# A change to a kernel

A Trainium2 kernel in raw Bass. Each change is traced through the code before it is run; then its result is given, and at the end why.

## The inputs

From the reference program:

~~~python
D_MODEL = 1024
BATCH = 1
SEQ = 512
DEPTH = 1
DEC_BATCH = 8
DEC_SEQ = 4
PAST_LEN = 2048
PAGE_SIZE = 128
N_META = 16
MLA_HEADS = 8
QK_NOPE = 64
QK_ROPE = 32
V_DIM = 64
Q_RANK = 256
KV_RANK = 128
ROPE_THETA = 10000.0
Q_BLOCK = 128
SM_SCALE = (QK_NOPE + QK_ROPE) ** -0.5
ML_HEADS = 4
ML_DH = 128
ML_W = ML_HEADS * ML_DH
CHUNK = 64
MLA_W = MLA_HEADS * V_DIM
MIX_W = MLA_W + ML_W
O_CQ = 0
O_CKV = O_CQ + Q_RANK
O_KR = O_CKV + KV_RANK
O_MQ = O_KR + QK_ROPE
O_MK = O_MQ + ML_W
O_MV = O_MK + ML_W
O_MO = O_MV + ML_W
O_G = O_MO + ML_W
IN_W = O_G + 2 * ML_HEADS
PEER_HEADS = 8
N_KEYS = 128
N_EXPERTS = N_KEYS * N_KEYS
PEER_DQ = 256
PEER_TOPK = 16
PEER_BLOCK = 256
DN_ALPHA = (2.0 * DEPTH) ** 0.25
DN_BETA = (8.0 * DEPTH) ** -0.25
EPS = 1e-5
kernel_name = "hymba_mla_mlstm_peer_step"
~~~

The reference program's inputs, by name, type and shape:

~~~text
x_prompt: float32 [1, 512, 1024]
x_sample: float32 [8, 4, 1024]
cache_ckv: float32 [1, 160, 128, 128]
cache_kpe: float32 [1, 160, 128, 32]
page_table: int32 [8, 16]
state_C: float32 [1, 8, 4, 128, 128]
state_n: float32 [1, 8, 4, 128]
state_m: float32 [1, 8, 4]
meta_tokens: float32 [16, 1024]
ln_in_g: float32 [1024]
ln_in_b: float32 [1024]
w_in: float32 [1, 1024, 2472]
b_gates: float32 [1, 8]
q_norm_g: float32 [1, 256]
w_qb: float32 [1, 256, 768]
kv_norm_g: float32 [1, 128]
w_kvb: float32 [1, 128, 1024]
mh_norm_g: float32 [1, 512]
w_o: float32 [1, 1024, 1024]
ln1_g: float32 [1, 1024]
ln1_b: float32 [1, 1024]
w_pq: float32 [1, 1024, 2048]
sub_keys: float32 [1, 8, 2, 128, 128]
expert_u: float32 [1, 16384, 1024]
expert_v: float32 [1, 16384, 1024]
ln2_g: float32 [1, 1024]
ln2_b: float32 [1, 1024]
~~~

## The kernel

This version passes the check below. Parts that the changes do not touch are left out, as marked.

~~~python
from contextlib import ExitStack
import concourse.bass as bass
from concourse import mybir
ALU = mybir.AluOpType
ACT = mybir.ActivationFunctionType
F32 = mybir.dt.float32
F32R = mybir.dt.float32r
I32 = mybir.dt.int32
U32 = mybir.dt.uint32
AX = mybir.AxisListType.X
D = 1024
KD = D // 128
NS = 32
SB, SS = 8, 4
# ... lines 15 to 17 left out
R = (80, 128, 96, 128, 128)
T = (0, 80, 208, 304, 432)
TI = len(R)
ST = 2
# ... lines 22 to 24 left out
GW = (208, 352)
# ... lines 26 to 28 left out
MH, DH = 4, 128
# ... lines 30 to 32 left out
PH, NK, TOPK = 8, 128, 16
ALPHA = float(2.0 ** 0.25)
BIG = 1e30
SLOTS = PH * TOPK
# ... lines 37 to 39 left out
CH = 32
NCH = GW[1] // CH
FSETS = (NF, SLOTS)
RING = 6
CHUNKS = 11
# ... lines 45 to 55 stand in the diff
              smask=SB * NS, lsel=NS, selb=SB, lastb=SB, pmask=1, part=1, part32=1, cos=TI * 16, sin=TI * 16)
VECS = dict(qg=QR, kvg=KVR, mhg=MH * DH, bg=2 * MH, m0=MH)
def offsets(table, at=0):
# ... lines 59 to 65 left out
HID = 5864
LNV = HID + TI * D
FB = LNV + 2 * D
HTA = FB + 7168
HTB = HTA + KD * GW[0]
TT0 = HTB + KD * GW[1]
# ... lines 72 to 78 left out
XB = ZK0 + 3 * 3 * 512
PQ0 = XB + 2 * KD * 512
# ... lines 81 to 85 left out
def build(nc, x, consts, vecs, lnin, ln1, ln2, wts, w_qb, w_uk, w_uv, sub_keys,
          eu, ev, ur, vr, cache, kpet, pages, ct0, nt0,
          o_y, o_ckv, o_kpe, o_c, o_n, o_m, o_cs, o_ns):
    with ExitStack() as ctx:
        lo = ctx.enter_context(nc.sbuf_tensor("lo", [128, BODY], F32))
# ... lines 91 to 96 stand in the diff
        hi = whole.enter_context(nc.sbuf_tensor("hi", [128, TOP - BODY], F32))
        whole.close()
        def view(off, *dims, rows=128, r0=0):
            n = 1
            for d in dims:
                n *= d
            assert off + n <= BODY or off >= BODY, (off, n)
            a = lo[r0:r0 + rows, off:off + n] if off < BODY else hi[r0:r0 + rows, off - BODY:off - BODY + n]
            if len(dims) == 1:
                return a
            if len(dims) == 2:
                return a.rearrange("p (a b) -> p a b", a=dims[0])
            if len(dims) == 3:
                return a.rearrange("p (a b c) -> p a b c", a=dims[0], b=dims[1])
            return a.rearrange("p (a b c d) -> p a b c d", a=dims[0], b=dims[1], c=dims[2])
        def const(name, *dims, rows=128):
            off, n = (CO | VO)[name]
            return view(off, *(dims or (n,)), rows=rows)
# ... lines 115 to 134 left out
        lf, cum, cs = small(TI, MH), small(TI, MH), small(TI, MH)
        mmab = small(TI, 2, MH)
# ... lines 137 to 139 left out
        emm, am, nm = small(TI, MH), small(TI, MH), small(TI, MH)
# ... lines 141 to 144 left out
        cst = small(MH * DH + MH)
        nq, nqs = small(MH, SB, rows=NS), small(MH, rows=NS)
        wss, mlast, mrow = small(MH, rows=NS), small(MH, rows=NS), small(1, rows=NS)
        sR, wsb, aLb = small(MH, SB, rows=NS), small(MH, SB, rows=NS), small(MH * SB)
        nst, numT = small(MH, SB), small(MH, NS)
# ... lines 150 to 153 left out
        hid = view(HID, TI, D)
        lnv = view(LNV, 2, D)
        hT = [view(HTA, KD, GW[0]), view(HTB, KD, GW[1])]
# ... lines 157 to 202 left out
        ct = view(att[1].ct, MH * SB, DH)
# ... lines 204 to 232 left out
        ring = [view(FB + n * D, D) for n in range(RING)]
        FT = FB + RING * D
        idxs = view(FT, 2, SLOTS).bitcast(U32)
        gval, adot, hk = (view(FT + n * 2 * SLOTS, 2, SLOTS) for n in (1, 2, 3))
# ... lines 237 to 242 left out
        stage = [view(XB + n * NK * CH, NK, CH) for n in range(2)]
# ... lines 244 to 250 stand in the diff
        def rounded(name, at, *dims):
# ... lines 252 to 259 left out
        xh = rounded("xh", TT0, KD, GW[1])[:, :, :]
        xl = rounded("xl", TT0 + KD * GW[1], KD, GW[1])[:, :, :]
# ... lines 262 to 272 left out
        def as32(ap):
            return ap.bitcast(F32)
        s = {n: sem(n) for n in (
            "zeroed x0_in x1_in x_in ident_in consts_in ln_in ln1_in ln2_in w_in0 w_in1 uk_in qb_in ct_in sk_in "
            "dve_step act_step var_ready std_ready ln_done ht_ps ht_done z_ps z_done ssq_ready rms_std tok_done tt_ps tt_done "
# ... lines 278 to 296 stand in the diff
        def grp(i):
            return int(i >= ST)
# ... lines 299 to 313 left out
        def bc(ap, axis, n):
            return ap.unsqueeze(axis).broadcast_to(list(ap.shape[:axis]) + [n] + list(ap.shape[axis:]))
        block = ctx.enter_context(nc.Block())
        @block.sync
        def _(sp):
# ... lines 319 to 336 left out
                    sp.dma_start(o_ckv[tile(i), :], z0[0:R[i], i, QR:QR + KVR]).then_inc(s["out_tok"], 16)
                    sp.dma_start(o_kpe[tile(i), :], z0[0:R[i], i, QR + KVR:QR + KVR + ROPE]).then_inc(s["out_tok"], 16)
# ... lines 339 to 356 left out
            sp.wait_ge(s["ln_done"], TI)
# ... lines 358 to 364 stand in the diff
                chunk(n)
                if n == 7:
                    sp.wait_ge(s["ht_ps"], TI + 1)
                    sp.dma_start(hid[NF:128, 0, :], hid[0:NF, 0, :]).then_inc(s["dup_in"], 16)
            for n in range(13, 16):
                chunk(n)
            sp.wait_ge(s["tk_pick"], 2)
            sp.dma_start(wqb, w_qb).then_inc(s["qb_in"], 16)
            sp.dma_start(nst, nt0).then_inc(s["ct_in"], 16)
            def load_pages(b):
                with sp.Fori(0, PAGES // 8) as kq:
                    for r in range(4):
                        row = sp.value_load(pfirst[0:1, bass.ds(kq * 4 + (b * PAGES + r), 1)], min_val=0,
                                            max_val=cache.shape[0] - PAGE)
                        sp.dma_start(cach[b % 2][:, bass.ds(kq * 4 + r, 1), :].rearrange("p a c -> p (a c)"),
# ... lines 380 to 386 stand in the diff
            load_pages(1)
            for b in range(2, SB):
# ... lines 389 to 407 stand in the diff
            def load_u(pair, p):
                sp.dma_start(uraw[p].rearrange("p a d -> p (a d)"), eu[pair]).then_inc(u_in[p], 16)
            def load_v(pair, p):
                sp.dma_start(vraw[p].rearrange("p a d -> p (a d)"), ev[pair]).then_inc(v_in[p], 16)
# ... lines 412 to 447 stand in the diff
            sp.wait_ge(s["f_done"], 2 * sum(FSETS))
            sp.wait_ge(s["y_ps"], NK)
            sp.dma_start(ring[0][0:NF, :], hid[NF:128, 0, :]).then_inc(s["acc_in"], 16)
            for n, i in enumerate((1, 2, 3, 4)):
                sp.wait_ge(s["ln_done"], 2 * TI + n + 1)
                sp.dma_start(o_y[tile(i), :], hid[0:R[i], i, :]).then_inc(s["out_y"], 16)
# ... lines 454 to 457 left out
        def _(pe):
# ... lines 459 to 619 left out
                                 start=False, stop=True, tile_position=(0, 0)).then_inc(s["sm_s"], 1)
            def sm_turn(b):
                pe.wait_ge(s["sm_max"], b + 1)
                nc.tensor.transpose(ps[0:NS, 5, 128:256], smx, ident).then_inc(s["sm_mt"], 1)
            def sm_spread(b):
                pe.wait_ge(s["sm_dg"], b + 1)
                nc.tensor.matmul(ps[:, 5, 256:256 + NS], ones[0:NS, :], smd, start=True, stop=True).then_inc(s["sm_mb"], 1)
# ... lines 627 to 642 left out
                nc.tensor.transpose(ps[:, 7, 0:NS], smo, ident[0:NS, 0:NS]).then_inc(s["sm_t"], 1)
# ... lines 644 to 678 left out
            def old_states():
                pe.wait_ge(s["ct_in"], 32)
                for h in range(MH):
                    for b in range(SB):
                        nc.tensor.matmul(ps[:, 1, h * NS + 4 * b:h * NS + 4 * b + 4], ct[:, h * SB + b, :],
                                         mqT[1][:, h, 4 * b:4 * b + 4], start=True, stop=True)
                for h in range(MH):
# ... lines 686 to 705 stand in the diff
                last.then_inc(s["sst_ps"], 1)
                for b in range(SB):
                    pe.wait_ge(s["vwb_ready"], b + 1)
                    if b >= 2:
                        pe.wait_ge(s["sst_done"], b)
# ... lines 711 to 763 left out
            def expert_queries(g):
                pe.wait_ge(s["sk_in"], 16)
                for hp in range(2 * PH):
# ... lines 767 to 770 left out
                    if hp >= 4:
                        pe.wait_ge(s["pq_done"], b - 3)
                    for k in range(KD):
                        last = nc.tensor.matmul(ps[:, b % 4, 0:GW[g]], wring[:, n % 2, k, (hp % 4) * 128:(hp % 4 + 1) * 128],
                                                hT[g][:, k, :], start=(k == 0), stop=(k == KD - 1))
                    last.then_inc(s["pq_ps"], 1)
                    if hp >= 1:
# ... lines 778 to 784 stand in the diff
                    if i > ST:
                        pe.wait_ge(s["tr_done"], i - ST)
# ... lines 787 to 792 stand in the diff
                        if q >= 4:
                            pe.wait_ge(s["ev_done"], q - 3)
                        for u in range(4):
# ... lines 796 to 801 stand in the diff
                    pe.wait_ge(s["a_done"], n_free)
                for k in range(KD):
                    for a, b in ((uh, xh), (uh, xl), (ul, xh)):
                        last = nc.tensor.matmul(ps[:, 6 + p, 0:GW[1]], a[p][:, k * 128:(k + 1) * 128], b[:, k, :],
                                                start=(k == 0 and b is xh and a is uh), stop=(k == KD - 1 and a is ul))
                last.then_inc(s["s_ps"], 1)
            def down(p, n_h, first, final):
                pe.wait_ge(s["hl_done"], n_h)
                pe.wait_ge(s["vl_done"], n_h)
                for i in GROUPS[1]:
                    for a, b in ((hh, vh), (hh, vl), (hl, vh)):
                        for half in range(2):
                            last = nc.tensor.matmul(ps[0:R[i], 2 * slot(i) + half, :], a[p][:, local(i)],
                                                    b[p][:, half * 512:(half + 1) * 512],
# ... lines 816 to 826 stand in the diff
                if m + 1 < TI:
                    hidden_transposes(m + 1)
                projection(0, *(divmod(m, 2) if m < 8 else (4, m - 8)))
# ... lines 830 to 858 left out
            pe.wait_ge(s["sm_done"], SB)
# ... lines 860 to 863 left out
            mixed(1)
# ... lines 865 to 878 stand in the diff
            def step(ins):
# ... lines 880 to 882 left out
            def copy(out, in_):
                return nc.scalar.activation(out, in_, ACT.Copy)
# ... lines 885 to 1032 left out
            def softmax_exp(i, nh):
                act.wait_ge(s["tk_lin"], i + 1)
                nc.scalar.activation(ex[:, i % 2, 0:nh], cv2[i % 2][:, 0:nh], ACT.Exp).then_inc(s["tk_exp"], 1)
            def fetched_gelu(i):
                act.wait_ge(s["dots_done"], i + 1)
                n = FSETS[i]
                nc.scalar.activation(adot[:, i, 0:n], adot[:, i, 0:n], ACT.Gelu_apprx_tanh).then_inc(s["gg_done"], 1)
            def gates_copy(q):
                act.wait_ge(s["gm_ps"], q + 1)
                c, t = divmod(q, CH // 4)
                if t == 0 and c >= 2:
# ... lines 1044 to 1050 stand in the diff
                    if i > ST:
# ... lines 1052 to 1059 stand in the diff
                act.wait_ge(u_in[p[0]], n_in)
                if n_free is not None:
                    act.wait_ge(s["s_ps"], n_free)
                copy(uh[p[1]], uraw[p[0]][:, p[1], :]).then_inc(s["uh_done"], 1)
            def round_v(p, n_in, n_free):
                act.wait_ge(v_in[p[0]], n_in)
                if n_free is not None:
                    act.wait_ge(s["y_ps"], n_free)
                copy(vh[p[1]], vraw[p[0]][:, p[1], :]).then_inc(s["vh_done"], 1)
            def hidden_gelu(p, n_s, n_free):
                act.wait_ge(s["s_ps"], n_s)
                if n_free is not None:
                    act.wait_ge(s["hl_done"], n_free)
                nc.scalar.activation(ab[:, p, :], ps[:, 6 + p, 0:GW[1]], ACT.Gelu_apprx_tanh).then_inc(s["a_done"], 1)
            def round_hidden(p, n_hd, n_free):
                act.wait_ge(s["hd_done"], n_hd)
# ... lines 1076 to 1091 stand in the diff
                if i:
                    hidden_copies(i - 1)
# ... lines 1094 to 1119 left out
            forget_logs(1)
            attention(ST, TI - 1, samples=True)
# ... lines 1122 to 1150 stand in the diff
        def _(pool):
            nc.gpsimd.memset(view(V_END, HID - V_END), 0.0)
            nc.gpsimd.memset(view(Z0, TI * Z0W), 0.0).then_inc(s["zeroed"], 1)
            def fetch(n, table, i, k):
                if n >= RING:
                    pool.wait_ge(s["f_done"], n - RING + 1)
                nc.gpsimd.indirect_dma_start(ring[n % RING], None, table,
                                             bass.IndirectOffsetOnAxis(idxs[:, i, k:k + 1], 0)).then_inc(r_in[n % RING], 16)
# ... lines 1159 to 1165 left out
            def u_fetches(n0, n1):
                for n in range(n0, n1):
                    i = int(n >= NF)
                    if n in (0, NF):
                        pool.wait_ge(s["tk_pick"], i + 1)
                    fetch(n, ur, i, n - i * NF)
# ... lines 1172 to 1178 stand in the diff
            at = RING
            for b in range(SB):
                u_fetches(at, at + U_SAMPLE)
                at += U_SAMPLE
                if b + 2 < SB:
                    pool.wait_ge(s["sm_o"], b + 1)
# ... lines 1185 to 1205 stand in the diff
            steps = [0]
# ... lines 1207 to 1234 left out
                v.tensor_copy(pidx, pf).then_inc(s["idx_ready"], 1)
# ... lines 1236 to 1319 left out
            def fetched_gates(i):
                dve.wait_ge(s["gg_done"], i + 1)
                n = FSETS[i]
                v.tensor_tensor(hk[:, i, 0:n], adot[:, i, 0:n], gval[:, i, 0:n], ALU.mult)
# ... lines 1324 to 1372 left out
            def ml_tile(i):
# ... lines 1374 to 1439 left out
                v.tensor_scalar(rs4[0:r], mvh[0:r, :, 1], 1e-5, None, ALU.add).then_inc(s["hvar"], 1)
# ... lines 1441 to 1452 left out
                step(v.tensor_tensor(hf, hf, const("mhg", rows=r), ALU.mult))
# ... lines 1454 to 1475 stand in the diff
                step(v.tensor_tensor(nf, nf, aLb, ALU.mult))
                v.tensor_tensor(nf, nf, ps[:, 6, 0:32], ALU.add).then_inc(s["sst_done"], 1)
                def state_values(b):
                    if b >= 2:
                        dve.wait_ge(s["sst_ps"], b)
# ... lines 1481 to 1492 left out
            def sm_max(b):
# ... lines 1494 to 1499 left out
                v.tensor_tensor(smx[0:NS], smx[0:NS], own, ALU.max).then_inc(s["sm_max"], 1)
# ... lines 1501 to 1503 left out
                v.tensor_scalar(smd, ident[0:NS, 0:NS], mrow, None, ALU.mult).then_inc(s["sm_dg"], 1)
# ... lines 1505 to 1515 left out
                v.tensor_reduce(sme, pT[b % 2][:, 0:PAGES, :].rearrange("p g q -> p q g"), AX, ALU.add).then_inc(s["sm_sum"], 1)
# ... lines 1517 to 1519 left out
                v.tensor_scalar(smo, ps[0:NS, 6, 0:KVR], mrow, None, ALU.mult).then_inc(s["sm_div"], 1)
            def sm_out(b):
                dve.wait_ge(s["sm_t"], b + 1)
                v.tensor_copy(olT[1][:, :, 4 * b:4 * b + 4], ps[:, 7, 0:NS].rearrange("p (h t) -> p h t", h=NH)).then_inc(s["sm_done"], 1)
# ... lines 1524 to 1530 left out
                    v.scalar_tensor_tensor(seg, seg, ALPHA, ps[0:r, m % 4, :], ALU.mult, ALU.add).then_inc(s["res_done"], 1)
# ... lines 1532 to 1570 left out
                v.tensor_tensor(cv[:, 0:nh], cv[:, 0:nh], bc(tsum[:, 0:nh], 2, TOPK), ALU.subtract).then_inc(s["tk_lin"], 1)
# ... lines 1572 to 1617 left out
                    v.tensor_copy(idxs[:, i, 0:n], cf[:, 0:n]).then_inc(s["tk_pick"], 1)
# ... lines 1619 to 1642 left out
            def low_u(p, n):
                dve.wait_ge(s["uh_done"], n)
                v.tensor_tensor(ul[p[1]], uraw[p[0]][:, p[1], :], as32(uh[p[1]]), ALU.subtract).then_inc(s["ul_done"], 1)
            def low_v(p, n):
                dve.wait_ge(s["vh_done"], n)
                v.tensor_tensor(vl[p[1]], vraw[p[0]][:, p[1], :], as32(vh[p[1]]), ALU.subtract).then_inc(s["vl_done"], 1)
            def gated(a, n_g, n):
                dve.wait_ge(g_in[a // 4], n_g)
                dve.wait_ge(s["a_done"], n)
                h3 = ab[:, a % 2, :].rearrange("p (c t) -> p c t", c=NCH)
                v.tensor_tensor(h3, h3, gt[a // 4][:, :, a % 4, :], ALU.mult).then_inc(s["hd_done"], 1)
            def low_hidden(p, n):
# ... lines 1655 to 1679 stand in the diff
                    for k in range(LATE * q // 8, LATE * (q + 1) // 8):
# ... lines 1681 to 1688 stand in the diff
                for q in range(8):
                    block_step(j, q, final)
                    for u in range(2):
                        add_rows(j, n, 1, j * 16 + (2 * q + u - 16 * U_LOOP), None if first and n == 0 else done[1])
# ... lines 1693 to 1699 stand in the diff
            dve.wait_ge(s["x0_in"], 16)
# ... lines 1701 to 1736 left out
            for i in GROUPS[1]:
                ml_tile(i)
                dots(at, at + U_TILE)
                at += U_TILE
            new_states()
# ... lines 1742 to 1748 stand in the diff
                at += U_KEYS // 4
# ... lines 1750 to 1780 stand in the diff
            dve.wait_ge(s["y_ps"], NK)
# ... lines 1782 to 1791 left out
def shape_constants():
# ... lines 1793 to 1796 left out
    at = R[0]
    for i in range(1, TI):
        first = NS if i == ST else 0
# ... lines 1800 to 1817 left out
        for name, at in (("lt0", 0), ("ltc", 1), ("lt2", ST)):
# ... lines 1819 to 1872 left out
    eu = a["expert_u"][0].reshape(NK, NK // 2, 2, KD, 128).transpose(1, 4, 2, 3, 0).reshape(NK // 2, 128, 2 * D)
# ... lines 1874 to 1891 left out
        args.append(nc.dram_tensor(name, v.shape, mybir.dt.from_np(v.dtype), kind="ExternalInput").ap())
    for name, shape in outs.items():
        args.append(nc.dram_tensor(name, shape, F32, kind="ExternalOutput").ap())
# ... lines 1895 to 1905 left out
~~~

## The check

Each version is built for the chip and then run in the instruction-level simulator with its race detector on. The run must end, and the outputs must be finite and agree with the reference within bounds. A version can fail by a data race, a semaphore race, a deadlock, NaN or inf, wrong values, a read of memory that it has not written, or a refusal by the build. The simulator fills memory that was never written with NaN and refuses most reads of bytes that still belong to an earlier tile.

## Change 1, to the kernel above

~~~diff
--- before.py
+++ after.py
@@ -45,11 +45,15 @@
 LATE = 12
 U_SAMPLE = 4
 U_LAST = 8
-U_TILE = 8
+U_TILE = 12
 U_STATES = 8
-U_KEYS = 24
+U_KEYS = 40
 U_PRE = SB * U_SAMPLE + PH * U_LAST // 8 + 3 * U_TILE + U_STATES + U_KEYS
-U_LOOP = 8
+U_LOOP = 5
+HS = 24
+HS_GAP = 8
+HS_TURN = 2
+V_EARLY = 6 * HS // 8
 MASKW = [T[i] + R[i] for i in range(TI)]
 MASKO = [sum(MASKW[:i]) for i in range(TI)]
 CONSTS = dict(ident=128, iota=128, ones=128, mask=sum(MASKW), lt0=R[0], ltc=128, lt2=R[ST], sl63=128, sl127=128, sl95=128,
@@ -91,6 +95,7 @@
         ps = ctx.enter_context(nc.psum_tensor("ps", [128, 8, 512], F32))
         def sem(name):
             return ctx.enter_context(nc.semaphore(name))
+        early = nc.dram_tensor("early", [HS // 2, 128, 2, GW[1]], F32, kind="Internal").ap()
         held = nc.dram_tensor("held", [TI - ST, 128, D], F32, kind="Internal").ap()
         gates = nc.dram_tensor("gates", [NCH * NK, NK * CH], F32, kind="Internal").ap()
         whole = ExitStack()
@@ -244,7 +249,10 @@
         SCE = ZONE + 6144
         uraw = [view(at, 2, D) for at in (HTB, ZONE)]
         vraw = [view(ZONE + at, 2, D) for at in (2048, 4096)]
-        ab = view(HTB + 2048, 2, GW[1])
+        ab = view(PQ0, 2, GW[1])
+        ue = [view(TT0 + n * 2 * D, 2, D) for n in range(2)]
+        ae = [view(TT0 + 4 * D + n * GW[1], GW[1]) for n in range(2)]
+        ea = [view(HTA + n * 2 * GW[1], 2, GW[1]) for n in range(2)]
         gt = [view(XB + 4096 + p * NCH * 4 * CH, NCH, 4, CH) for p in range(2)]
         assert SCE + D <= ZT
         placed = [BODY]
@@ -278,19 +286,21 @@
             "q_ps q_done rot_done qrt_ps qrt_done qrc_ready qrs_ps qs_ready ls_abs ls_log lf_ready cum_ps cs_ready "
             "mla_s mla_max mla_exp mla_p mla_tps mla_pt mla_o mla_done "
             "dg_ready dg_ps ml_m ml_w ml_qk ml_int ml_sel ws_lin ws_exp vw_ready cst_ps cst_done ml_p ml_tps ml_pt ml_num ml_h "
-            "hvar hstd ml_gated inter_ps numt_done numi_ps inter_done "
-            "mlast_ps sws_lin sws_exp sel_ready sel_ps wsb_done vwb_ready sst_ps sst_done "
-            "held_out held_in pb_in idx_ready c_in0 c_in1 d_in0 d_in1 sm_s sm_max sm_mt sm_dg sm_mb sm_sub sm_exp sm_sum sm_o sm_div sm_t sm_done "
-            "xm_ps xm_done wo_ps res_done pq_ps pq_done sc_ps sc_done tk_lists tk_lin tk_exp tk_pick dup_in "
+            "hvar hstd ml_gated inter_ps inter_done "
+            "nst_ps sst_lin sws_exp vwb_ready sst_ps sst_done "
+            "held_io pb_in idx_ready c_in0 c_in1 d_in0 d_in1 sm_s sm_max sm_mt sm_dg sm_mb sm_sub sm_exp sm_sum sm_o sm_div sm_t sm_done "
+            "xm_ps xm_done wo_ps res_done pq_ps pq_done sc_ps sc_done tk_lin tk_exp tk_pick dup_in "
             "r_in0 r_in1 r_in2 r_in3 r_in4 r_in5 f_done dots_done gg_done "
             "tr_ps tr_done oh1_done oh2_done gm_ps ev_done gs_in0 gs_in1 "
-            "u_in0 u_in1 v_in0 v_in1 g_in0 g_in1 xh_done xl_done uh_done ul_done vh_done vl_done s_ps a_done hd_done hh_done hl_done "
-            "y_ps acc_in out_tok out_c out_cs out_y").split()}
+            "early_in0 early_in1 es_ps ea_done eo_out0 eo_out1 u_in0 u_in1 v_in0 v_in1 g_in0 g_in1 xh_done xl_done uh_done ul_done vh_done vl_done s_ps a_done hd_done hh_done hl_done "
+            "y_ps acc_in out_tok out_state out_y").split()}
         w_in = [s["w_in0"], s["w_in1"]]
         c_in, d_in = [s[f"c_in{n}"] for n in range(2)], [s[f"d_in{n}"] for n in range(2)]
         r_in = [s[f"r_in{n}"] for n in range(RING)]
         u_in, v_in, g_in = ([s[f"{k}_in0"], s[f"{k}_in1"]] for k in "uvg")
         gs_in = [s["gs_in0"], s["gs_in1"]]
+        early_in = [s["early_in0"], s["early_in1"]]
+        eo_out = [s[f"eo_out{n}"] for n in range(2)]
         ZB, QB, MB, WB, PB = (0, 12), (0, 14), (0, 6), (0, 4), (0, 16)
         NZ, NQ, NX, NW = (12, 16), (14, 15), (6, 7), (4, 6)
         NJ = TI * NH
@@ -358,7 +368,7 @@
             sp.dma_start(lnv, ln1).then_inc(s["ln1_in"], 16)
             chunk(5)
             sp.wait_ge(s["ht_ps"], TI)
-            sp.dma_start(held.rearrange("i p d -> p i d"), hid[:, ST:TI, :]).then_inc(s["held_out"], 16)
+            sp.dma_start(held.rearrange("i p d -> p i d"), hid[:, ST:TI, :]).then_inc(s["held_io"], 16)
             chunk(6)
             tokens_out(0)
             for n in range(7, 13):
@@ -380,7 +390,7 @@
                                      cache[bass.ds(row, PAGE), :])\
                             .then_inc(c_in[b % 2], 16)
             sp.wait_ge(s["idx_ready"], 1)
-            sp.wait_ge(s["held_out"], 16)
+            sp.wait_ge(s["held_io"], 16)
             load_pages(0)
             tokens_out(1)
             sp.wait_ge(s["qs_ready"], 1)
@@ -389,19 +399,18 @@
                 sp.wait_ge(s["sm_o"], b - 1)
                 load_pages(b)
             sp.wait_ge(s["sm_done"], SB)
-            sp.dma_start(hid[:, ST:TI, :], held.rearrange("i p d -> p i d")).then_inc(s["held_in"], 16)
+            sp.dma_start(hid[:, ST:TI, :], held.rearrange("i p d -> p i d")).then_inc(s["held_io"], 16)
             sp.dma_start(lnv, ln1).then_inc(s["ln1_in"], 16)
             sp.wait_ge(s["mla_o"], NJ)
             sp.dma_start(ct, ct0).then_inc(s["ct_in"], 16)
             sp.wait_ge(s["cst_done"], TI)
-            sp.dma_start(o_c, cst[:, 0:512]).then_inc(s["out_c"], 16)
-            sp.dma_start(o_n, cst[:, 512:516]).then_inc(s["out_c"], 16)
-            sp.dma_start(o_m.rearrange("(i p) h -> p i h", p=128), mmab[:, :, 1, :]).then_inc(s["out_c"], 16)
+            sp.dma_start(o_c, cst[:, 0:512]).then_inc(s["out_state"], 16)
+            sp.dma_start(o_n, cst[:, 512:516]).then_inc(s["out_state"], 16)
+            sp.dma_start(o_m.rearrange("(i p) h -> p i h", p=128), mmab[:, :, 1, :]).then_inc(s["out_state"], 16)
             sp.wait_ge(s["sst_done"], SB + 1)
-            sp.dma_start(o_cs, ct).then_inc(s["out_cs"], 16)
-            sp.dma_start(o_ns, nst).then_inc(s["out_cs"], 16)
-            sp.wait_ge(s["out_c"], 48)
-            sp.wait_ge(s["out_cs"], 32)
+            sp.dma_start(o_cs, ct).then_inc(s["out_state"], 16)
+            sp.dma_start(o_ns, nst).then_inc(s["out_state"], 16)
+            sp.wait_ge(s["out_state"], 80)
             for n in range(16, 22):
                 chunk(n)
             table = gates.rearrange("(c e) (b t) -> e c b t", c=NCH, t=CH)
@@ -412,36 +421,68 @@
             def load_gates(quad, p):
                 sp.dma_start(gt[p].rearrange("p c b t -> p c (b t)"),
                              table[:, :, bass.ds(quad * 4, 4), :].rearrange("e c b t -> e c (b t)")).then_inc(g_in[p], 16)
-            sp.wait_ge(s["xl_done"], 1)
+            def load_early_u(pair):
+                sp.dma_start(ue[pair % 2].rearrange("p a d -> p (a d)"), eu[pair]).then_inc(early_in[pair % 2], 16)
+            def store_early(b):
+                sp.wait_ge(s["ea_done"], b + 1)
+                sp.dma_start(early[b // 2, :, b % 2, :], ae[b % 2]).then_inc(eo_out[b % 2], 16)
+                if b % 2 and b // 2 + 2 < HS // 2:
+                    load_early_u(b // 2 + 2)
+            def load_early_a(pair):
+                sp.dma_start(ea[pair % 2], early[pair]).then_inc(early_in[pair % 2], 16)
             sp.wait_ge(s["out_tok"], 32 * TI)
-            load_u(0, 0)
+            sp.wait_ge(s["xm_done"], MB[1] + NX[1])
+            load_early_u(0)
+            load_early_u(1)
+            for b in range(HS_GAP + HS_TURN):
+                store_early(b)
             for c in range(NCH):
+                if c < (HS - HS_GAP - HS_TURN) // 2:
+                    store_early(HS_GAP + HS_TURN + 2 * c)
+                    store_early(HS_GAP + HS_TURN + 2 * c + 1)
                 if c == (T[TI - 1] - S0) // CH + 1:
                     sp.wait_ge(s["oh2_done"], (T[TI - 1] - S0) // 4 + 1)
                     load_v(0, 0)
-                    load_u(1, 1)
+                    load_u(HS // 2 + 1, 1)
                     sp.dma_start(lnv, ln2).then_inc(s["ln2_in"], 16)
+                    for n in range(2):
+                        sp.wait_ge(eo_out[n], 8 * HS)
+                    load_early_a(0)
+                    load_early_a(1)
                 sp.wait_ge(s["ev_done"], CH // 4 * (c + 1))
                 sp.dma_start(gates[c * NK:(c + 1) * NK, :], stage[c % 2].rearrange("p e t -> p (e t)")).then_inc(gs_in[c % 2], 16)
             load_v(1, 1)
             sp.wait_ge(gs_in[0], 16 * ((NCH + 1) // 2))
             sp.wait_ge(gs_in[1], 16 * (NCH // 2))
-            for p in range(2):
-                load_gates(p, p)
+            for q in range(2):
+                load_gates(q, q)
+            for b in range(HS):
+                if b % 2 == 0:
+                    if b // 2 + 2 < HS // 2:
+                        sp.wait_ge(s["hd_done"], b + 2)
+                        load_early_a(b // 2 + 2)
+                    sp.wait_ge(s["vl_done"], b + 2)
+                    load_v(b // 2 + 2, b // 2 % 2)
+                if b % 4 == 3:
+                    sp.wait_ge(s["hd_done"], b + 1)
+                    load_gates(b // 4 + 2, b // 4 % 2)
+                if b == 6:
+                    sp.wait_ge(s["xl_done"], 1)
+                    load_u(HS // 2, 0)
             def refill(j, q):
                 if q % 2 == 0:
                     sp.wait_ge(s["ul_done"], j * 8 + (q + 2))
-                    load_u(j * 4 + (q // 2 + 2), q // 2 % 2)
-                    sp.wait_ge(s["vl_done"], j * 8 + (q + 2))
-                    load_v(j * 4 + (q // 2 + 2), q // 2 % 2)
+                    load_u(j * 4 + (HS // 2 + q // 2 + 2), q // 2 % 2)
+                    sp.wait_ge(s["vl_done"], j * 8 + (HS + q + 2))
+                    load_v(j * 4 + (HS // 2 + q // 2 + 2), q // 2 % 2)
                 if q % 4 == 3:
-                    sp.wait_ge(s["hd_done"], j * 8 + (q + 1))
-                    load_gates(j * 2 + (q // 4 + 2), q // 4)
-            with sp.Fori(0, NK // 8 - 1) as j:
+                    sp.wait_ge(s["hd_done"], j * 8 + (HS + q + 1))
+                    load_gates(j * 2 + (HS // 4 + q // 4 + 2), q // 4)
+            with sp.Fori(0, (NK - HS) // 8 - 1) as j:
                 for q in range(8):
                     refill(j, q)
             for q in range(0, 4, 2):
-                sp.wait_ge(s["ul_done"], NK - 8 + q + 2)
+                sp.wait_ge(s["ul_done"], NK - HS - 8 + q + 2)
                 load_u(NK // 2 - 2 + q // 2, q // 2)
                 sp.wait_ge(s["vl_done"], NK - 8 + q + 2)
                 load_v(NK // 2 - 2 + q // 2, q // 2)
@@ -686,20 +727,20 @@
                     last = nc.tensor.matmul(ps[0:NS, 1, 256 + h * SB:256 + (h + 1) * SB], mqT[1][:, h, 0:NS], nst[:, h, :],
                                             start=True, stop=True)
                 last.then_inc(s["inter_ps"], 1)
-                pe.wait_ge(s["numt_done"], 1)
+                pe.wait_ge(s["inter_done"], 1)
                 for h in range(MH):
                     last = nc.tensor.transpose(ps[0:NS, 3, h * 128:(h + 1) * 128], numT[:, h, :], ident)
-                last.then_inc(s["numi_ps"], 1)
-                pe.wait_ge(s["inter_done"], 1)
+                last.then_inc(s["inter_ps"], 1)
+                pe.wait_ge(s["inter_done"], 2)
             def new_states():
                 pe.wait_ge(s["cst_done"], TI)
                 pe.wait_ge(s["ml_gated"], TI)
                 nc.tensor.matmul(ps[0:NS, 7, 8:8 + MH], const("lsel", rows=NS), mmab[0:NS, ST, 0, :],
-                                 start=True, stop=True).then_inc(s["mlast_ps"], 1)
-                pe.wait_ge(s["sel_ready"], 1)
+                                 start=True, stop=True).then_inc(s["nst_ps"], 1)
+                pe.wait_ge(s["sst_lin"], 2)
                 nc.tensor.matmul(ps[:, 7, 16:48], ones[0:NS, :], sR.rearrange("p h b -> p (h b)"),
-                                 start=True, stop=True).then_inc(s["sel_ps"], 1)
-                pe.wait_ge(s["wsb_done"], 1)
+                                 start=True, stop=True).then_inc(s["nst_ps"], 1)
+                pe.wait_ge(s["sst_lin"], 3)
                 for h in range(MH):
                     last = nc.tensor.matmul(ps[:, 6, h * SB:(h + 1) * SB], zk[0:NS, 0, h * 128:(h + 1) * 128], wsb[:, h, :],
                                             start=True, stop=True)
@@ -778,7 +819,20 @@
                         keys(b - 1)
                 keys(PB[g] + 2 * PH - 1)
                 pe.wait_ge(s["sc_done"], PB[g] + 2 * PH)
+            def early_up(n0, n1):
+                for n in range(n0, n1):
+                    b, k = divmod(n, KD)
+                    if k == 0:
+                        pe.wait_ge(early_in[b // 2 % 2], 16 * (b // 4 + 1))
+                        if b >= 2:
+                            pe.wait_ge(s["ea_done"], b - 1)
+                    last = nc.tensor.matmul(ps[:, 5 + 2 * (b % 2), 0:GW[1]], ue[b // 2 % 2][:, b % 2, k * 128:(k + 1) * 128],
+                                            hT[1][:, k, :], start=(k == 0), stop=(k == KD - 1))
+                    if k == KD - 1:
+                        last.then_inc(s["es_ps"], 1)
             def gate_products():
+                at = HS_GAP * KD
+                early_up(0, at)
                 for i in GROUPS[1]:
                     r = R[i]
                     pe.wait_ge(s["tk_pick"], i + 1)
@@ -787,6 +841,9 @@
                     for n in range(3):
                         last = nc.tensor.transpose(ps[:, 6, n * r:(n + 1) * r], pick[0:r, n, :], ident[0:r, 0:r])
                     last.then_inc(s["tr_ps"], 1)
+                    if i == ST:
+                        early_up(at, at + HS_TURN * KD)
+                        at += HS_TURN * KD
                     for q in range((T[i] - S0) // 4, (T[i] - S0 + r) // 4):
                         pe.wait_ge(s["oh1_done"], q + 1)
                         pe.wait_ge(s["oh2_done"], q + 1)
@@ -796,6 +853,9 @@
                             last = nc.tensor.matmul(ps[:, q % 4, u * NK:(u + 1) * NK], oh1[q % 3][:, u, :], oh2[q % 3][:, u, :],
                                                     start=True, stop=True)
                         last.then_inc(s["gm_ps"], 1)
+                        if at < HS * KD:
+                            early_up(at, at + 2)
+                            at += 2
             def up(p, n_u, n_free):
                 pe.wait_ge(s["ul_done"], n_u)
                 if n_free is not None:
@@ -816,11 +876,11 @@
                                                     start=(first and a is hh and b is vh), stop=(final and a is hl),
                                                     skip_group_check=True)
                 last.then_inc(s["y_ps"], 1)
-            def eight(j, first=False, final=False):
+            def eight(j, final=False):
                 for q in range(8):
                     if not (final and q >= 6):
                         up(q % 2, j * 8 + (q + 3), j * 8 + (q + 1))
-                    down(q % 2, j * 8 + (q + 1), first and q == 0, final and q == 7)
+                    down(q % 2, j * 8 + (HS + q + 1), False, final and q == 7)
             pe.wait_ge(s["ident_in"], 16)
             hidden_transposes(0)
             for m in range(NZ[0]):
@@ -865,14 +925,17 @@
             output(1)
             expert_queries(1)
             gate_products()
-            pe.wait_ge(s["xl_done"], 1)
             pe.wait_ge(s["ev_done"], GW[1] // 4)
-            up(0, 1, None)
-            up(1, 2, None)
-            eight(0, first=True)
-            with pe.Fori(1, NK // 8 - 1) as j:
+            pe.wait_ge(s["ea_done"], HS)
+            for b in range(HS):
+                if b == HS - 2:
+                    pe.wait_ge(s["xl_done"], 1)
+                if b >= HS - 2:
+                    up(b % 2, b + 3 - HS, None)
+                down(b % 2, b + 1, b == 0, False)
+            with pe.Fori(0, (NK - HS) // 8 - 1) as j:
                 eight(j)
-            eight(NK // 8 - 1, final=True)
+            eight((NK - HS) // 8 - 1, final=True)
         @block.scalar
         def _(act):
             steps = [0]
@@ -1044,7 +1107,16 @@
                     act.wait_ge(gs_in[c % 2], 16 * (c // 2))
                 copy(stage[c % 2][:, :, 4 * t:4 * t + 4].rearrange("p e t -> p t e"),
                      ps[:, q % 4, :].rearrange("p (t e) -> p t e", t=4)).then_inc(s["ev_done"], 1)
+            def early_gelu(b):
+                act.wait_ge(s["es_ps"], b + 1)
+                if b >= 2:
+                    act.wait_ge(eo_out[b % 2], 16 * (b // 2))
+                nc.scalar.activation(ae[b % 2], ps[:, 5 + 2 * (b % 2), 0:GW[1]], ACT.Gelu_apprx_tanh).then_inc(s["ea_done"], 1)
             def gate_products():
+                for b in range(HS_GAP):
+                    early_gelu(b)
+                    if b == 3:
+                        softmax_exp(ST, PH)
                 for i in GROUPS[1]:
                     r = R[i]
                     act.wait_ge(s["tr_ps"], slot(i) + 1)
@@ -1052,8 +1124,14 @@
                         act.wait_ge(s["oh1_done"], (T[i] - S0) // 4)
                         act.wait_ge(s["oh2_done"], (T[i] - S0) // 4)
                     copy(ohT[:, :, 0:r], ps[:, 6, 0:3 * r].rearrange("p (n t) -> p n t", n=3)).then_inc(s["tr_done"], 1)
+                    if i == ST:
+                        for b in range(HS_GAP, HS_GAP + HS_TURN):
+                            early_gelu(b)
                     for q in range((T[i] - S0) // 4, (T[i] - S0 + r) // 4):
                         gates_copy(q)
+                        b = HS_GAP + HS_TURN + q // 4
+                        if q % 4 == 3 and b < HS:
+                            early_gelu(b)
                         if i + 1 < TI and q == (T[i] - S0) // 4 + 8:
                             softmax_exp(i + 1, PH)
             def round_u(p, n_in, n_free):
@@ -1076,16 +1154,16 @@
                 if n_free is not None:
                     act.wait_ge(s["y_ps"], n_free)
                 copy(hh[p], ab[:, p, :]).then_inc(s["hh_done"], 1)
-            def eight(j, first=False, final=False):
+            def eight(j, final=False):
                 for q in range(8):
                     a, b, c = (q + 1) % 8, (q + 3) % 8, (q + 1) // 8
                     if not (final and q == 7):
-                        hidden_gelu(a % 2, j * 8 + (q + 2), None if first and q == 0 else j * 8 + q)
+                        hidden_gelu(a % 2, j * 8 + (q + 2), j * 8 + (HS + q))
                     if not (final and q >= 5):
                         round_u((b // 2 % 2, b % 2), j * 32 + (16 * (b // 4 + 1) + 32 * ((q + 3) // 8)), j * 8 + (q + 2))
                     if not (final and q == 7):
-                        round_hidden(a % 2, j * 8 + (q + 2), None if first and q == 0 else j * 8 + q)
-                        round_v((a // 2 % 2, a % 2), j * 32 + (16 * (a // 4 + 1) + 32 * c), None if first and q == 0 else j * 8 + q)
+                        round_hidden(a % 2, j * 8 + (HS + q + 2), j * 8 + (HS + q))
+                        round_v((a // 2 % 2, a % 2), j * 32 + (4 * HS + 16 * (a // 4 + 1) + 32 * c), j * 8 + (HS + q))
             act.wait_ge(s["zeroed"], 1)
             for i in range(TI):
                 root(i, i)
@@ -1122,29 +1200,34 @@
             attention(TI - 1, TI)
             for i in GROUPS[1]:
                 ml_tile(i)
-            act.wait_ge(s["sws_lin"], 1)
+            act.wait_ge(s["sst_lin"], 1)
             nc.scalar.activation(wss, wss, ACT.Exp).then_inc(s["sws_exp"], 1)
             mixed(1)
             output_norms(1)
             expert_queries(1)
             fetched_gelu(0)
-            copy(xh, hT[1]).then_inc(s["xh_done"], 1)
-            softmax_exp(ST, PH)
             gate_products()
             act.wait_ge(gs_in[0], 16 * ((NCH + 1) // 2))
-            for n in range(3):
-                round_u((n // 2, n % 2), 16, n - 1 if n == 2 else None)
-                if n == 1:
-                    hidden_gelu(0, 1, None)
+            round_v((0, 0), 16, None)
             round_hidden(0, 1, None)
-            round_v((0, 0), 16, None)
-            eight(0, first=True)
-            with act.Fori(1, U_LOOP) as j:
+            for b in range(HS):
+                if b + 1 >= HS:
+                    hidden_gelu((b + 1) % 2, b + 2 - HS, b)
+                if b + 3 >= HS:
+                    m = b + 3 - HS
+                    round_u((m // 2 % 2, m % 2), 16 * (m // 4 + 1), m - 1 if m >= 2 else None)
+                a = b + 1
+                round_hidden(a % 2, a + 1, a - 1 if a >= 2 else None)
+                round_v((a // 2 % 2, a % 2), 16 * (a // 4 + 1), a - 1 if a >= 2 else None)
+                if b == 1:
+                    act.wait_ge(s["es_ps"], HS)
+                    copy(xh, hT[1]).then_inc(s["xh_done"], 1)
+            with act.Fori(0, U_LOOP) as j:
                 eight(j)
             fetched_gelu(1)
-            with act.Fori(U_LOOP, NK // 8 - 1) as j:
+            with act.Fori(U_LOOP, (NK - HS) // 8 - 1) as j:
                 eight(j)
-            eight(NK // 8 - 1, final=True)
+            eight((NK - HS) // 8 - 1, final=True)
             for n, i in enumerate((1, 2, 3, 4, 0)):
                 root(i, 2 * TI + n)
         @block.gpsimd
@@ -1172,7 +1255,7 @@
             u_fetches(0, RING)
             pool.wait_ge(s["idx_ready"], 1)
             pool.wait_ge(s["tk_pick"], 2)
-            pool.wait_ge(s["held_out"], 16)
+            pool.wait_ge(s["held_io"], 16)
             load_pages(0)
             pool.wait_ge(s["qs_ready"], 1)
             load_pages(1)
@@ -1185,21 +1268,24 @@
                     load_pages(b + 2)
             u_fetches(at, U_PRE)
             n = U_PRE
+            for b in range(V_EARLY):
+                fetch(n, vr, 0, b)
+                n += 1
             for j in range(U_LOOP):
                 for k in range(LATE):
                     fetch(n, ur, 1, U_PRE - NF + LATE * j + k)
                     n += 1
                     if k % 2:
-                        fetch(n, vr, 0, (LATE // 2) * j + k // 2)
+                        fetch(n, vr, 0, V_EARLY + (LATE // 2) * j + k // 2)
                         n += 1
-            for j in range(NK // 8 - U_LOOP):
+            for j in range(NK // 16):
                 for q in range(8):
                     fetch(n, vr, 1, 16 * j + 2 * q)
                     n += 1
                     fetch(n, vr, 1, 16 * j + 2 * q + 1)
                     n += 1
                     if q % 4 == 3:
-                        fetch(n, vr, 0, (LATE // 2) * U_LOOP + 2 * j + q // 4)
+                        fetch(n, vr, 0, V_EARLY + (LATE // 2) * U_LOOP + 2 * j + q // 4)
                         n += 1
         @block.vector
         def _(dve):
@@ -1454,22 +1540,22 @@
                 v.tensor_tensor(zo[0:r, n, :], zo[0:r, n, :], hf, ALU.mult).then_inc(s["ml_gated"], 1)
             def old_states():
                 dve.wait_ge(s["inter_ps"], 1)
-                v.tensor_copy(numT, ps[:, 1, 0:128].rearrange("p (h t) -> p h t", h=MH)).then_inc(s["numt_done"], 1)
+                v.tensor_copy(numT, ps[:, 1, 0:128].rearrange("p (h t) -> p h t", h=MH)).then_inc(s["inter_done"], 1)
                 step(v.tensor_tensor(nq, ps[0:NS, 1, 256:288].rearrange("p (h b) -> p h b", h=MH),
                                      bc(const("selb", rows=NS), 1, MH), ALU.mult))
                 v.tensor_reduce(nqs, nq, AX, ALU.add)
-                dve.wait_ge(s["numi_ps"], 1)
+                dve.wait_ge(s["inter_ps"], 2)
                 step(v.tensor_copy(numi, ps[0:NS, 3, :].rearrange("p (h v) -> p h v", h=MH)))
                 v.tensor_copy(numT[0:1, 0, 0:1], numT[0:1, 0, 0:1]).then_inc(s["inter_done"], 1)
             def new_states():
-                dve.wait_ge(s["mlast_ps"], 1)
+                dve.wait_ge(s["nst_ps"], 1)
                 step(v.tensor_copy(mlast, ps[0:NS, 7, 8:8 + MH]))
-                v.tensor_tensor(wss, cs[0:NS, ST, :], mlast, ALU.subtract).then_inc(s["sws_lin"], 1)
-                v.tensor_tensor(sR, bc(am[0:NS, ST, :], 2, SB), bc(const("lastb", rows=NS), 1, MH), ALU.mult).then_inc(s["sel_ready"], 1)
+                v.tensor_tensor(wss, cs[0:NS, ST, :], mlast, ALU.subtract).then_inc(s["sst_lin"], 1)
+                v.tensor_tensor(sR, bc(am[0:NS, ST, :], 2, SB), bc(const("lastb", rows=NS), 1, MH), ALU.mult).then_inc(s["sst_lin"], 1)
                 dve.wait_ge(s["sws_exp"], 1)
-                v.tensor_tensor(wsb, bc(wss, 2, SB), bc(const("selb", rows=NS), 1, MH), ALU.mult).then_inc(s["wsb_done"], 1)
-                dve.wait_ge(s["wsb_done"], 1)
-                dve.wait_ge(s["sel_ps"], 1)
+                v.tensor_tensor(wsb, bc(wss, 2, SB), bc(const("selb", rows=NS), 1, MH), ALU.mult).then_inc(s["sst_lin"], 1)
+                dve.wait_ge(s["sst_lin"], 3)
+                dve.wait_ge(s["nst_ps"], 2)
                 step(v.tensor_copy(aLb, ps[:, 7, 16:48]))
                 nf = nst.rearrange("p h b -> p (h b)")
                 dve.wait_ge(s["sst_ps"], 1)
@@ -1655,25 +1741,39 @@
                 dve.wait_ge(s["hh_done"], n)
                 v.tensor_tensor(hl[p], ab[:, p, :], as32(hh[p]), ALU.subtract).then_inc(s["hl_done"], 1)
             NU = sum(FSETS)
+            U_AT = U_PRE + V_EARLY
             def late_dot(j, k, col):
-                dve.wait_ge(r_in[k % RING], j * 48 + (16 * (U_PRE // RING) + 16 * (k // RING + 1)))
+                dve.wait_ge(r_in[k % RING], j * 48 + (16 * (U_AT // RING) + 16 * (k // RING + 1)))
                 v.tensor_tensor_reduce(ring[k % RING], ring[k % RING], hid[:, 1, :], 1.0, 0.0, ALU.mult, ALU.add, dlate[:, col:col + 1])\
                     .then_inc(s["f_done"], 1)
             def add_rows(j, k, i, col, before):
-                dve.wait_ge(r_in[k % RING], j * 48 + (16 * (U_PRE // RING) + 16 * (k // RING + 1)))
+                dve.wait_ge(r_in[k % RING], j * 48 + (16 * (U_AT // RING) + 16 * (k // RING + 1)))
                 if before is not None:
-                    dve.wait_ge(s["f_done"], j * 18 + (U_PRE + before))
+                    dve.wait_ge(s["f_done"], j * 18 + (U_AT + before))
                 v.scalar_tensor_tensor(hid[:, i, :], ring[k % RING], hk[:, i, bass.ds(col, 1)], hid[:, i, :], ALU.mult, ALU.add)\
                     .then_inc(s["f_done"], 1)
+            def early_add(k):
+                n = U_PRE + k
+                dve.wait_ge(r_in[n % RING], 16 * (n // RING + 1))
+                if k:
+                    dve.wait_ge(s["f_done"], n)
+                v.scalar_tensor_tensor(hid[:, 0, :], ring[n % RING], hk[:, 0, k:k + 1], hid[:, 0, :], ALU.mult, ALU.add)\
+                    .then_inc(s["f_done"], 1)
+            def early_gated(b):
+                dve.wait_ge(g_in[b // 4 % 2], 16 * (b // 8 + 1))
+                dve.wait_ge(early_in[b // 2 % 2], 4 * HS + 16 * (b // 4 + 1))
+                v.tensor_tensor(ab[:, b % 2, :].rearrange("p (c t) -> p c t", c=NCH),
+                                ea[b // 2 % 2][:, b % 2, :].rearrange("p (c t) -> p c t", c=NCH),
+                                gt[b // 4 % 2][:, :, b % 4, :], ALU.mult).then_inc(s["hd_done"], 1)
             def block_step(j, q, final):
                 a, b = (q + 1) % 8, (q + 3) % 8
                 if not (final and q == 7):
-                    gated(a, j * 16 + 16 * ((q + 1) // 8 + 1), j * 8 + (q + 2))
+                    gated(a, j * 16 + (2 * HS + 16 * ((q + 1) // 8 + 1)), j * 8 + (q + 2))
                 if not (final and q >= 5):
                     low_u((b // 2 % 2, b % 2), j * 8 + (q + 4))
                 if not (final and q == 7):
-                    low_hidden(a % 2, j * 8 + (q + 2))
-                    low_v((a // 2 % 2, a % 2), j * 8 + (q + 2))
+                    low_hidden(a % 2, j * 8 + (HS + q + 2))
+                    low_v((a // 2 % 2, a % 2), j * 8 + (HS + q + 2))
             def eight_dots(j, first=False):
                 for q in range(8):
                     block_step(j, q, False)
@@ -1681,8 +1781,8 @@
                         n = k + k // 2
                         late_dot(j, n, k)
                         if k % 2:
-                            add_rows(j, n + 1, 0, j * (LATE // 2) + k // 2, None if first and k == 1 else n - 1)
-                dve.wait_ge(s["f_done"], j * 18 + (U_PRE + 17))
+                            add_rows(j, n + 1, 0, j * (LATE // 2) + (V_EARLY + k // 2), None if first and k == 1 else n - 1)
+                dve.wait_ge(s["f_done"], j * 18 + (U_AT + 17))
                 v.tensor_copy(adot[:, 1, bass.ds(j * LATE + (U_PRE - NF), LATE)], dlate)
             def eight_adds(j, first=False, final=False):
                 n, done = 0, [-2, 0]
@@ -1693,7 +1793,7 @@
                         n += 1
                         done[1] = n
                     if q % 4 == 3:
-                        add_rows(j, n, 0, j * 2 + (LATE // 2 * U_LOOP - 2 * U_LOOP + q // 4), None if first and q == 3 else done[0])
+                        add_rows(j, n, 0, j * 2 + (V_EARLY + LATE // 2 * U_LOOP - 2 * U_LOOP + q // 4), None if first and q == 3 else done[0])
                         n += 1
                         done[0] = n
             dve.wait_ge(s["zeroed"], 1)
@@ -1742,7 +1842,7 @@
             dots(at, at + U_STATES)
             at += U_STATES
             dve.wait_ge(s["ln1_in"], 32)
-            dve.wait_ge(s["held_in"], 16)
+            dve.wait_ge(s["held_io"], 32)
             output(1)
             for q0 in range(0, 16, 4):
                 dots(at, at + U_KEYS // 4)
@@ -1750,31 +1850,45 @@
                 dve.wait_ge(s["sc_done"], PB[1] + q0 + 4)
                 for i in GROUPS[1]:
                     best_keys(i, q0)
-            dve.wait_ge(s["xh_done"], 1)
-            v.tensor_tensor(xl, hT[1], as32(xh), ALU.subtract).then_inc(s["xl_done"], 1)
             choose(ST)
             for i in GROUPS[1]:
                 if i > ST:
                     choose(i)
                     onehots(i - 1, 28, 32)
             onehots(TI - 1, 0, 32)
-            fetched_gates(0)
-            low_u((0, 0), 1)
-            low_u((0, 1), 2)
-            gated(0, 16, 1)
-            low_u((1, 0), 3)
+            dve.wait_ge(s["gm_ps"], GW[1] // 4)
+            early_gated(0)
             low_hidden(0, 1)
             low_v((0, 0), 1)
+            fetched_gates(0)
+            for b in range(HS):
+                a = b + 1
+                if a < HS:
+                    early_gated(a)
+                else:
+                    gated(0, 2 * HS + 16, 1)
+                if b + 3 >= HS:
+                    m = b + 3 - HS
+                    low_u((m // 2 % 2, m % 2), m + 1)
+                low_hidden(a % 2, a + 1)
+                low_v((a // 2 % 2, a % 2), a + 1)
+                if b == 2:
+                    dve.wait_ge(s["xh_done"], 1)
+                    for n in range(2):
+                        dve.wait_ge(eo_out[n], 8 * HS)
+                    v.tensor_tensor(xl, hT[1], as32(xh), ALU.subtract).then_inc(s["xl_done"], 1)
+                for k in range(6 * (b % 8) // 8 + 6 * (b // 8), 6 * (b % 8 + 1) // 8 + 6 * (b // 8)):
+                    early_add(k)
             eight_dots(0, first=True)
             with dve.Fori(1, U_LOOP) as j:
                 eight_dots(j)
-            dve.wait_ge(s["f_done"], U_PRE + 18 * U_LOOP)
+            dve.wait_ge(s["f_done"], U_AT + 18 * U_LOOP)
             v.tensor_scalar(hid[:, 1, :], hid[:, 1, :], ALPHA, None, ALU.mult).then_inc(s["dots_done"], 1)
             fetched_gates(1)
             eight_adds(U_LOOP, first=True)
-            with dve.Fori(U_LOOP + 1, NK // 8 - 1) as j:
+            with dve.Fori(U_LOOP + 1, (NK - HS) // 8 - 1) as j:
                 eight_adds(j)
-            eight_adds(NK // 8 - 1, final=True)
+            eight_adds((NK - HS) // 8 - 1, final=True)
             dve.wait_ge(s["f_done"], 2 * NU)
             dve.wait_ge(s["ln2_in"], 16)
             layer_norm(hid[:, 1, :], 1, 2 * TI)
~~~

### Trace

1. The diff, in order.
- Constants: U_TILE 8→12, U_KEYS 24→40, U_LOOP 8→5; HS=24, HS_GAP, HS_TURN and V_EARLY=18 are new.
- DRAM `early` is new. `ab` moves to PQ0; `ue` and `ae` lie at TT0, `ea` at HTA.
- Semaphores: several are merged (`held_io`, `inter_ps`/`inter_done`, `nst_ps`, `sst_lin`, `out_state`), `tk_lists` is dropped, and `early_in`, `es_ps`, `ea_done`, `eo_out` are added.
- SP: early loads and stores, and reindexed refills.
- PE: `early_up` on banks 5 and 7, and a 24-trip `down` loop.
- ACT: `early_gelu`, later `xh`.
- Pool: V_EARLY fetches, and new loop counts over ring slots `r_in`.
- DVE: `early_add`, `early_gated`, `U_AT`, and shifted waits.

2. Merged semaphores. Can `pool.wait_ge(s["held_io"], 16)` be met by the second DMA? That DMA follows `sm_done >= SB`, which needs pages loaded after the wait, so no. `sst_lin` is raised 1, 2, 3 by DVE alone; ACT waits 1, PE waits 2 and 3, and the third increment sits behind `sws_exp`. `inter_ps` and `nst_ps` rise on PE only, to 2 each, with DVE's replies between. `out_state` is waited at 80 = 5 x 16, its full total. Six names come in and eight go out, so the count falls. These close.

3. Early up products. Block b uses `ue[b // 2 % 2]` and waits `early_in` at 16*(b//4+1). Pair 2 is loaded by `store_early(3)` after `ea_done >= 4`, so blocks 0 and 1 have been read. `ae[b % 2]` is rewritten only after `eo_out` reaches 16*(b//2): b=2 needs 16, which is the store of block 0. The bank alternates 5, 7, and block b waits `ea_done >= b-1`, so the Gelu of b-2 has left that bank. Gate products use banks 0 to 3 and 6, which are disjoint from these.

4. Does the interleave stall? After the first ten blocks, PE issues 2 of 8 k steps per q, so block 10 ends at q=3 and block 23 at q=55. ACT runs `early_gelu(10 + q//4)` at q%4==3, the same pace. SP at c=0 waits for `ea_done` 11 and 12 (q=3 and q=7), then `ev_done` 8; at c=6 it stores 22 and 23. At c=8 it waits `eo_out` 8*24=192 each: 12 stores x 16. No cycle appears.

5. Reuse of TT0 and HTB. `xh` covers TT0 to +2816 and follows `es_ps >= HS`, so PE has finished with `ue`. `xl` covers +2816 to +5632, over `ae` at +4096; DVE waits both `eo_out` at 192. `uraw[0]` overlays hT[1] and is loaded after `xl_done`. What shared TT0 or PQ0 earlier stands in omitted lines, so that part stays open.

6. The 24-trip consumer loop. `early_gated(2)` rewrites ab[0] after `low_hidden(0)` on DVE, which waited `hh_done` 1, so ACT has read it. `round_hidden(a)` waits `y_ps` a-1, freeing hh[a%2]. `early_in` for `ea` starts at 4*24=96, exactly six u loads per parity. The last trip, b=23, uses `gated(0, 64, 1)`: quad 6 is the fourth load of g_in[0], 64. It closes.

7. Now the row ring. Is the total right? U_PRE = 8*4 + 8*8//8 + 3*12 + 8 + 40 = 32+8+36+8+40 = 124. The former value was 32+8+24+8+24 = 96. NF follows from `sp.dma_start(hid[NF:128, 0, :], hid[0:NF, 0, :])`: 128-NF = NF, so 64. The old u rows were 96 + 12*8 = 192 = 64+128. The new u rows are 124 + 12*5 = 184, eight short of 192.

8. Counting pool fetches by loop: 124 + 18 + 5*18 + 8*18 = 376. DVE's `f_done` increments are the same number: 142, then 5 x 18, then 8 x 18. SP, and DVE through `dve.wait_ge(s["f_done"], 2 * NU)`, need 384. On this count alone the last wait is never met. Columns 120 to 127 of `adot[:, 1, :]` are also not written by the late copies, whose last one covers 60+48 to 119.

9. Something earlier depends on the same sum. `late_dot` picks `ring[k % RING]` and waits `16 * (U_AT // RING) + 16 * (k // RING + 1)`. That takes U_AT to be a multiple of 6, as 96 was. U_AT = 124+18 = 142, and 142 = 6*23 + 4. For j=0, k=0, DVE uses ring[0] and waits r_in[0] >= 16*23+16 = 384. Pool, however, put fetch n=142 into ring[142 % 6] = ring[4].

10. What does ring[0] hold at that moment? Fetches with n%6==0 are 0, 6, ..., 138, and 138 is the 24th, bringing r_in[0] to 384. `early_add(14)` has n=138, so it already waited for that value, and the new wait at 384 adds nothing. The next fetch into ring[0] is n=144. Pool issues it on `f_done >= 144-6+1 = 139`, which `early_add(14)` itself supplies. DVE still has `early_add(15)` to `early_add(17)` and the b=23 work ahead of `eight_dots(0)`.

11. Could another wait order n=144 against `late_dot(0, 0)`? Its completion would raise r_in[0] to 400, and DVE asks only for 384. Before the dot, DVE passes r_in[3], r_in[4], r_in[5] of n=141, 136, 137 or the like, and block semaphores; none is raised by the completion of n=144. The Trainium skill's DMA page states that only the full completion increment shows that the data has landed, and here it is not awaited. `late_dot` both reads and writes ring[0] in place, while the fetch writes the same 128 x 1024 floats.

12. Following k=1: ring[1] waits r_in[1] >= 384, which is n=139; pool sends n=145 into ring[1] on `f_done >= 140`. The same gap repeats. At k=2, slot 2 is due n=146 on `f_done >= 141`, again with only 384 awaited. The mismatch is systematic, not an edge of one trip.

13. Weighing. The early-block machinery closes where its lines are printed. The ring arithmetic does not: U_AT is not a multiple of RING and the u rows are eight short. First met is the unordered pair on ring[0], the indirect DMA for n=144 against the first `late_dot`, present on every schedule. The missing 8 `f_done` counts would stop the run only at the end, and wrong values would follow the wrong rows. The forecast is a data race report, with a hang at the final `f_done` wait as the runner-up.

Verdict before the run: it fails with a data race (chance of passing: 3 in 100).

### Result

The version failed with a data race.

~~~text
RaceCondition: Single-core race (core 0)
READ(lo) without proper synchronization with prior op WRITE(lo) that updates r_in0 to 400, but this READ only waited on r_in0 >= 384. The prior op is SDMA packets on SWDGE queue 0 (qPoolDynamic) engines 0,1,2,3,4,5,6,7,8,9,10,11,12,13,14,15 (#240 on engine 0).
Prior Instruction I-8325 :  PL DMACopy out=[dt.float32@lo_set+13032:[[24680, 128], [1, 1024]]] in=[dt.float32@vr_set:[[1024, 16384], [1, 1024]], dt.uint32@lo_set+19194:[[24680, 128], [1, 1]], R[Pool_last_index_8323]] queue=qPoolDynamic mode=Copy oob_is_err=True cce_op=AluOpType.bypass single_packet=False ant_dge_precooked=False  update:S[r_in0]+=16
Current Instruction I-12376 : DVE TENSOR_TENSOR_REDUCE wait:S[r_in0]>=384 out=[dt.float32@lo_set+13032:[[24680, 128], [1, 1024]], dt.float32@lo_set+5815:[[24680, 128], [1, 1]]] in=[dt.float32@lo_set+13032:[[24680, 128], [1, 1024]], dt.float32@lo_set+6888:[[24680, 128], [1, 1024]], 0, 1] isa_opcode=174 verify=True op_name=TENSOR_TENSOR_REDUCE rd1_en=True subdim=0 shape=CustomDveShape.TTSS imm2=0.0 row=1 perf_max=0 stateful=False 
~~~

## Trying a fix

Steps 7 to 10 found this: r_in0 reaching 400 is the fetch n=144 into ring[0], while the first late_dot waits 384. U_PRE=124 makes U_AT 142, off RING. U_KEYS=48 supplies the eight missing rows: U_PRE=132, U_AT=150=25*6, and 132+12*5=192.

~~~diff
--- before.py
+++ after.py
@@ -48,5 +48,5 @@
 U_TILE = 12
 U_STATES = 8
-U_KEYS = 40
+U_KEYS = 48
 U_PRE = SB * U_SAMPLE + PH * U_LAST // 8 + 3 * U_TILE + U_STATES + U_KEYS
 U_LOOP = 5
~~~

The first late_dot now waits for 416 on ring[0], the count that fetch 150 completes. Fetches total 132+18+90+144=384, matching the final f_done wait, and the late copies fill columns 68 to 127. Each key turn takes 12 dots. The first late add to hid[:, 0, :] has no f_done wait, but hh_done 26 follows hd_done 26 and likely orders it. Remaining risk is a hidden fault in the later loops or left-out lines. Chance of passing: 86 in 100.

The patched version passed the check.

The pass bears out the count: the slots, the awaited counts, the u rows and the final total of 384 agree. It does not single out which wait orders the first late add, which the forecast calls likely. The patch cures the fault and gives up no part of the change: eight more u rows are fetched and dotted in the key turns, two more in each. The patched version was not run on a chip.

## Why change 1 failed

`late_dot` and `add_rows` pick `ring[k % RING]` with k counted from zero and wait from `U_AT // RING`, while Pool puts fetch n in `ring[n % RING]`; the two agree only if `RING` divides `U_AT`. The unchanged kernel was safe because its base was 96 = 6*16.

A chip would be harmed: the row of fetch 142 lies in `ring[4]`, so the dot takes a wrong row at any timing. The chip was not run.

The trace in hindsight. The forecast of a data race was right, and steps 9 and 10 decided it.

Step 2, "Six names come in and eight go out": ten come in and twelve go out, still two fewer.

Step 3, "Pair 2 is loaded by `store_early(3)` after `ea_done >= 4`": `b // 2 + 2` is 2 at b=1, so it is `store_early(1)` after `ea_done >= 2`.

Step 8's second fault, 376 against 384, is absent from the patched version; its hang was not run. Step 5's doubt about omitted earlier users of TT0 and PQ0 is met only by the patched version's simulator pass.

To carry over. When a change moves the number of fetches ahead of a loop that picks ring slots from its own zero, check that the new base is a multiple of the ring depth, or that the loop adds the base to the index from which it takes its slots and counts, and recount the fetches against the final total.
